# A change to a kernel

A Trainium2 kernel in raw Bass. Each change is traced through the code before it is run; then its result is given, and at the end why.

## The inputs

From the reference program:

~~~python
D_MODEL = 1024
BATCH = 1
SEQ = 512
DEPTH = 2
N_MIXERS = 2
N_A_LAYERS = (DEPTH + 1) // 2
N_B_LAYERS = DEPTH // 2
HG_EXPAND = 128
HG_HEADS = D_MODEL // HG_EXPAND
HG_KDIM = HG_EXPAND
HG_VDIM = D_MODEL // HG_HEADS
HG_CHUNK = 32
ATT_HEAD_DIM = 128
ATT_HEADS = D_MODEL // ATT_HEAD_DIM
DILATED_GROUPS = ((128, 1), (512, 4), (2048, 16))
N_GROUPS = len(DILATED_GROUPS)
ATT_QKV_COLS = N_GROUPS * 3 * ATT_HEADS * ATT_HEAD_DIM
ROPE_THETA = 500000.0
ROPE_DIM = ATT_HEAD_DIM // 4
D_FF = -(-(8 * D_MODEL) // (3 * 256)) * 256
NORM_EPS = 1e-6
ATT_HEADS_2 = 8
ATT_KV_HEADS = 2
ATT_HEAD_DIM_2 = 64
ATT_GROUP = ATT_HEADS_2 // ATT_KV_HEADS
WINDOW = 128
ATT_BLOCK = 128
ROPE_DIM_2 = ATT_HEAD_DIM_2 // 4
M_HEADS = 4
M_QK_DIM = 64
M_V_DIM = 128
M_CHUNK = 64
D_FF_2 = 4 * D_MODEL
EPS = 1e-6
ATT_Q_W = ATT_HEADS_2 * ATT_HEAD_DIM_2
ATT_KV_W = ATT_KV_HEADS * ATT_HEAD_DIM_2
M_QK_W = M_HEADS * M_QK_DIM
M_V_W = M_HEADS * M_V_DIM
D_IN = sum(IN_WIDTHS)
def setup_inputs(seed=0):
    out = dict(first_inputs(seed))
    for name, value in second_inputs(seed + 1).items():
        if name != "x":
            out[name + "_2"] = value
    return out
def setup_inputs(seed=0):
    import zlib
    import numpy as np
    out = dict(_drawn_inputs(seed))
    spreads = {}
    factors = {'norm_mix_2': 6.487,
     'att_q_norm_2': 8.0,
     'att_k_norm_2': 8.0,
     'att_sinks_2': 34.363,
     'm_head_norm_2': 8.0,
     'norm_ffn_2': 3.713}
    for name, (base, spread) in spreads.items():
        noise = np.random.default_rng([zlib.crc32(name.encode()), seed]).standard_normal(out[name].shape)
        drawn = base * np.exp(spread * noise) if base else spread * noise
        out[name] = jnp.asarray(drawn.astype(out[name].dtype))
    for name, factor in factors.items():
        out[name] = (out[name] * factor).astype(out[name].dtype)
    return out
~~~

## The kernel

This version passes the check below. Parts that the changes do not touch are left out, as marked.

~~~python
import concourse.bass as bass
import numpy as np
from concourse import mybir
from contextlib import ExitStack
F32 = mybir.dt.float32
F32R = mybir.dt.float32r
BF16 = mybir.dt.bfloat16
U16 = mybir.dt.uint16
I32 = mybir.dt.int32
ACT = mybir.ActivationFunctionType
ALU = mybir.AluOpType
AX = mybir.AxisListType.X
P = 128
S = 512
D = 1024
KT = D // P
TB = S // P
NEG = -1.0e30
EPS = 1e-6
HG_HEADS, HG_CHUNK = 8, 32
# ... lines 21 to 25 left out
SW_HEADS, SW_DIM = 8, 64
M_HEADS, M_CHUNK, M_DK = 4, 64, 64
FF2 = 4096
Z = {"q_a": 0, "k_a": 512, "v_a": 640, "q_m": 768, "k_m": 1024, "v_m": 1280, "o_m": 1792, "if": 2304, "gate": 2312}
ADA_BLOCKS = 12
ADA_FIRST = 4
SLOTS = 3
def constants():
# ... lines 34 to 39 left out
    mask32 = (s // HG_CHUNK == c // HG_CHUNK) & (s <= c)
# ... lines 41 to 50 left out
    first = {k: np.asarray(v, np.float32) for k, v in f.items()}
# ... lines 52 to 67 left out
    second = {k: np.asarray(v, np.float32) for k, v in g.items()}
# ... lines 69 to 96 left out
class Counts:
    def __init__(self, eng):
        self.eng, self.seen, self.given = eng, {}, {}
    def take(self, sem, n=1):
        self.seen[sem] = self.seen.get(sem, 0) + n
        self.eng.wait_ge(sem, self.seen[sem])
    def skip(self, sem, n):
        self.seen[sem] = self.seen.get(sem, 0) + n
    def at(self, sem):
        return self.seen.get(sem, 0)
    def give(self, ins, sem, n=1):
        ins.then_inc(sem, n)
        self.given[sem] = self.given.get(sem, 0) + n
    def made(self, sem, n):
        self.given[sem] = self.given.get(sem, 0) + n
    def own(self, sem):
        self.eng.wait_ge(sem, self.given[sem])
def gemm_plan():
    plan, order = {}, []
    def add(name, blocks, ktiles, evictor):
        chunks = -(-ktiles // 4)
        order.append(name)
        plan[name] = dict(blocks=blocks, chunks=chunks, ktiles=ktiles, evictor=evictor)
    def ffn1(l):
# ... lines 121 to 130 stand in the diff
    for p in range(4):
        add(f"at_qk{p}", 3, KT, "act")
    add("at_out", 2, KT, "dve")
    ffn1(1)
    for l in range(2):
# ... lines 136 to 152 left out
def build(nc, a, out, where1, where2, where3, stop=None):
    plan, order, n_chunks = gemm_plan()
# ... lines 155 to 158 left out
    def sb(name, shape, dt=F32, stack=None):
        return (stack or ctx).enter_context(nc.sbuf_tensor(name, shape, dt))
    def sem(name):
        return ctx.enter_context(nc.semaphore(name))
    with ctx:
        hT = sb("hT", [P, KT, S])
        yT = sb("yT", [P, KT, S])
        u_hi, u_lo = sb("u_hi", [P, KT, S], F32R), sb("u_lo", [P, KT, S], F32R)
        w_hi = [sb(f"w_hi{i}", [P, 4, 512], F32R) for i in range(SLOTS)]
        with ExitStack() as room:
            raw = [sb(f"raw{i}", [P, 4, 512], F32, room) for i in range(SLOTS)]
        w_lo = [sb(f"w_lo{i}", [P, 4, 512], F32R) for i in range(SLOTS)]
        tmp = sb("tmp", [P, 8, S])
# ... lines 172 to 179 stand in the diff
            sel4, selk = sb("sel4", [P, 512], F32, room), sb("selk", [P, 2, P], F32, room)
        ada_raw = sb("ada_raw", [P, 2, 4, 512])
        ada_room = ExitStack()
        acc, mask32 = sb("acc", [P, 512], F32, ada_room), sb("mask32_sb", [P, P], F32, ada_room)
        with ExitStack() as room:
            hg_q, hg_f, hg_g = (sb(n, [P, 8, S], F32, room) for n in ("hg_q", "hg_f", "hg_g"))
            hg_v = sb("hg_v", [P, TB, D], F32, room)
            decay = sb("decay", [P, HG_HEADS, S // HG_CHUNK], F32, room)
# ... lines 188 to 210 left out
        hg_state = yT[:, 0:4, :].rearrange("p a (b c) -> p (a b) c", c=P)
# ... lines 212 to 220 left out
        G = ctx.enter_context(nc.psum_tensor("G", [P, 4, 512], F32))
        X = ctx.enter_context(nc.psum_tensor("X", [P, 4, 512], F32))
        s_raw = [sem(f"raw_landed{i}") for i in range(SLOTS)]
        s_hi, s_lo = sem("w_hi_ready"), sem("w_lo_ready")
        s_inner, s_tile = sem("inner_chunk_used"), sem("tile_summed")
        s_free = {"act": sem("act_freed_tile"), "dve": sem("dve_freed_tile")}
        s_in, s_con, s_con2 = sem("inputs_landed"), sem("masks_landed"), sem("rope_tables_landed")
        s_ada, s_ada_first = [sem("ada_landed0"), sem("ada_landed1")], sem("first_ada_landed1")
        s_astep, s_asum, s_mod = sem("ada_product_added"), sem("ada_summed"), sem("mod_ready")
        s_dve, s_act = sem("dve_order"), sem("act_order")
        s_sq, s_sqd, s_std = sem("square_ready"), sem("square_summed"), sem("std_ready")
        s_diag, s_spread = sem("rstd_on_diagonal"), sem("rstd_spread")
        s_yout, s_ysum, s_rstd = sem("half_y_copied"), sem("half_y_summed"), sem("rstd_ready")
        s_part, s_first, s_acc, s_mix = sem("half_tile_summed"), sem("first_square_ready"), sem("first_squares_added"), sem("mix_ready")
        s_h, s_n, s_uhi, s_u = sem("h_tile_ready"), sem("normed_tile_ready"), sem("u_hi_ready"), sem("u_ready")
        s_silu, s_ff, s_fhi, s_fr = sem("silu_ready"), sem("hidden_ready"), sem("hidden_hi_ready"), sem("hidden_split")
# ... lines 237 to 244 stand in the diff
        ws = {k: sem("window_" + k) for k in ("q_squares", "k_squares", "q_sums", "k_sums", "q_std", "k_std", "q_scaled", "q_rotated", "k_rotated", "k_spread", "k_ready",
                                              "scores", "maximum", "weights", "normalized", "transposed", "copied", "output", "done", "sinks")}
        s_gate = sem("gates_ready")
        at = {k: sem("attention_" + k) for k in ("rotated", "scores", "maximum", "weights", "transposed", "copied",
                                                 "output", "scaled", "output_transposed", "done")}
        s_rope1, s_res, s_out = sem("first_rope_done"), sem("result_ready"), sem("result_written")
# ... lines 251 to 260 left out
        LBC, HNG, MHN = 104, 112, 120
        NMIX, NFFN, QN, KN = 64, 80, 96, 98
        A1, C1, A2, C2 = 0, 8, 16, 24
        blk = lambda j: slice(j * P, (j + 1) * P)
# ... lines 265 to 287 left out
        def z_ended(T):
            if not 8 <= T - 1 < Z_TICKS:
                return None
            kind, b, s, m = z_tick(T - 1)
# ... lines 292 to 297 left out
            return 62 + 4 * h
        def heads_at(T, after):
            return [h for h in range(M_HEADS) if head_start(h) + after == T]
        def keys_of(i):
# ... lines 302 to 313 stand in the diff
        HEADS = set(TAILS.values())
        half = [slice(0, 256), slice(256, 512)]
        def half_tile(hf, m):
            return G[:, 2 * hf + m // 2, (m % 2) * 256:(m % 2) * 256 + 256]
# ... lines 318 to 344 left out
        def wait_used(eng, c):
            name, b, s = where_chunk[c]
            g = plan[name]
            if s < g["chunks"] - 1:
                eng.wait_ge(s_inner, g["inner0"] + b * (g["chunks"] - 1) + s + 1)
            else:
                eng.wait_ge(s_tile, g["t0"] + 4 * b + 4)
# ... lines 352 to 359 stand in the diff
                return one(a["attn_w_out"][0])
            if name == "at_v":
                return [(0, rows(a["attn_w_in"][0])[:, :, (b // 2) * 3 * D + 2 * D + (b % 2) * 512:][:, :, 0:512])]
            if name.startswith("at_qk"):
# ... lines 364 to 473 left out
        def _(act):
            n = Counts(act)
            sc = nc.scalar
            def split(name, b, s):
                g = plan[name]
                c = g["c0"] + b * g["chunks"] + s + 2
                if c >= n_chunks:
                    return
                slot = c % SLOTS
                act.wait_ge(s_raw[slot], landed(c))
                nk, w = extent(c)
                sc.copy(w_hi[slot][:, 0:nk, 0:w], raw[slot][:, 0:nk, 0:w]).then_inc(s_hi, 1)
            def linear(name, evict, after=None, bs=None):
                g = plan[name]
                for b in bs or blocks(name):
                    for s in range(g["chunks"] - 1):
                        split(name, b, s)
                    evict(g, b)
                    split(name, b, g["chunks"] - 1)
                    if after:
                        after(b)
            def evicted(g, b, m, *instructions):
                act.wait_ge(s_tile, b * 4 + (g["t0"] + m + 1))
                for f in instructions[:-1]:
                    f()
                instructions[-1]().then_inc(s_free["act"], 1)
# ... lines 500 to 517 left out
                    act.wait_ge(s_tile, g["t0"] + 4 + 2 * i + 2)
# ... lines 519 to 532 left out
                        act.wait_ge(s_tile, g["t0"] + m + 1)
# ... lines 534 to 670 left out
            def split_tiles(src, hi, s_done, ready=None):
                for k in range(KT):
                    if ready:
                        ready(k)
                    n.give(sc.copy(hi[:, k, :], src[:, k, :]), s_done)
# ... lines 676 to 678 left out
            for s in range(2):
                act.wait_ge(s_raw[s], 32)
                sc.copy(w_hi[s][:, :, :], raw[s][:, :, :]).then_inc(s_hi, 1)
            sc.sem_inc(s_free["act"], 4)
            def first_norm(l, q, ready, src):
                norm(ready, src)
                to_u(lambda k: mix[:, 32 * l + 16 * q + k:32 * l + 16 * q + k + 1],
# ... lines 686 to 712 stand in the diff
                    act.wait_ge(at["transposed"], t + 1)
                    nb, pt = w0 // P, att_pt[t % 2]
                    if i < TB - 1:
                        sc.copy(pt[:, 0:w0], X[:, 2, 0:w0])
                        ins = sc.copy(pt[0:32 * (i + 1), w0:w0 + 256], X[0:32 * (i + 1), 2, w0:w0 + 256])
# ... lines 718 to 720 left out
                for t in att_at(T, 1):
# ... lines 722 to 724 left out
                    sc.activation(att_p[t % 2][:, 0:w], X[:, t % 2, 0:w], ACT.Exp, bias=stat[:, c + 1:c + 2], scale=ATT_SCALE,
                                  accum_out=stat[:, c + 2:c + 3]).then_inc(at["weights"], 1)
                for t in att_at(T, 7):
                    if t % TB == TB - 1:
                        h = t // TB
                        act.wait_ge(at["output_transposed"], h + 1)
                        sc.copy(yT[:, h, :].rearrange("p (i a r) -> p i a r", i=TB, r=4), X[:, 3, :].rearrange("p (i r a) -> p i a r", i=TB, r=4)).then_inc(at["done"], 1)
# ... lines 732 to 748 left out
                    act.wait_ge(s_tile, plan["at_out"]["t0"])
# ... lines 750 to 771 left out
            def window(T, l):
# ... lines 773 to 776 left out
                for u in win_at(T, 1):
                    c = 12 * (u % 2)
                    n.take(ws["maximum"])
                    for a_ in range(2):
                        sc.activation(win_p[u % 2][:, 256 * a_:256 * a_ + 256], X[:, a_, 0:256], ACT.Exp,
                                      bias=stat[:, c + 2 + a_:c + 3 + a_], scale=SW_DIM ** -0.5, accum_out=stat[:, c + 4 + a_:c + 5 + a_])
# ... lines 783 to 829 left out
            def z_ticks(l):
                z_freed[0] = plan[f"z{l}"]["mine"] + 20
                for T in range(8, Z_TICKS):
# ... lines 833 to 838 left out
                        act.wait_ge(s_tile, plan[f"br{l}"]["t0"])
# ... lines 840 to 843 left out
                    if ended is not None and ended[0] != "br":
                        kind, b, m = ended
                        z_evict(l, kind, b, m)
                    kind, b, s, m = z_tick(T)
# ... lines 848 to 854 left out
            def z_evict(l, kind, b, m):
# ... lines 856 to 872 left out
                elif m < 2:
                    evicted(g, b, m, lambda: sc.copy(z_om[:, 2 + m, :], G[:, m, :]))
                else:
                    evicted(g, b, m, lambda: sc.activation(z_if[:, m - 2, :], G[0:4, m, :], ACT.Identity, bias=gbias[:, 2 * l + m - 2:2 * l + m - 1]))
# ... lines 877 to 897 stand in the diff
                    def gates(g, b):
                        for m in range(2):
                            act.wait_ge(s_tile, b * 4 + (g["t0"] + m + 1))
                            act.wait_ge(s_free["dve"], b * 4 + (g["mine"] - 1 + m))
                            sc.activation(fold(silu_g[:, m, :]), summed_tile(name, b, m), ACT.Silu).then_inc(s_silu, 1)
                        for m in range(2):
                            act.wait_ge(s_free["dve"], b * 4 + (g["mine"] + 3 + m))
                            sc.copy(hid_hi[:, b * 2 + m, :], hid_f[:, m, :]).then_inc(s_fhi, 1)
# ... lines 906 to 948 left out
        def _(dve):
            n = Counts(dve)
            v = nc.vector
            tt, ts, stt = v.tensor_tensor, v.tensor_scalar, v.scalar_tensor_tensor
            def link(ins):
                n.give(ins, s_dve)
                n.own(s_dve)
            def split(name, b, s):
                g = plan[name]
                c = g["c0"] + b * g["chunks"] + s + 2
                if c >= n_chunks:
                    return
                slot = c % SLOTS
                dve.wait_ge(s_hi, c + 1)
                nk, w = extent(c)
                tt(w_lo[slot][:, 0:nk, 0:w], raw[slot][:, 0:nk, 0:w], w_hi[slot][:, 0:nk, 0:w].bitcast(F32), ALU.subtract).then_inc(s_lo, 1)
            def linear(name, evict, after=None, bs=None):
                g = plan[name]
                for b in bs or blocks(name):
                    ada = ada_index(name, b)
                    for s in range(g["chunks"] - 1):
                        split(name, b, s)
                    if ada is not None:
                        ada_products(ada)
                    evict(g, b)
                    if ada is not None:
                        ada_add(ada)
                    split(name, b, g["chunks"] - 1)
                    if after is not None:
                        after(b)
            def evicted(g, b, m, f):
                dve.wait_ge(s_tile, b * 4 + (g["t0"] + m + 1))
# ... lines 981 to 988 stand in the diff
                        dve.wait_ge(s_ada_first, i * 16 + 16)
                    else:
                        dve.wait_ge(s_ada[1], i * 16 + (16 - 16 * ADA_FIRST))
                    for k in range(4):
                        c = cond[:, 4 * s + k:4 * s + k + 1]
                        if s == k == 0:
                            ins = ts(acc[:, :], ada_raw[:, 0, 0, :], c, None, ALU.mult)
                        else:
                            dve.wait_ge(s_astep, i * 8 + (4 * s + k))
                            ins = stt(acc[:, :], ada_raw[:, s, k, :], c, acc[:, :], ALU.mult, ALU.add)
                        ins.then_inc(s_astep, 1)
            def ada_add(i):
                dve.wait_ge(s_asum, i + 1)
                tt(mod[:, bass.ds(i * 4, 4)], X[:, 3, 0:4], cols_a[:, bass.ds(i * 4, 4)], ALU.add).then_inc(s_mod, 1)
# ... lines 1003 to 1017 left out
            def split_lo(src, hi, lo, s_done):
                for k in range(KT):
                    n.take(s_done)
                    n.give(tt(lo[:, k, :], src[:, k, :], hi[:, k, :].bitcast(F32), ALU.subtract), s_u)
            parts = [0]
            def boundary(name):
                g = plan[name]
                s0 = g["chunks"] - 2
                c0, summed = residual(name), name.startswith("ffn_out")
# ... lines 1027 to 1048 left out
                def reciprocal(hf):
                    n.take(s_std)
                    j = slice(2 * hf, 2 * hf + 2)
                    n.give(v.reciprocal(rstd[:, 1, j], rstd[:, 0, j]), s_rstd)
                def scaled(hf, i):
# ... lines 1054 to 1070 left out
                        dve.wait_ge(s_tile, g["t0"] + 4 + 2 * i + 2)
# ... lines 1072 to 1081 left out
                        dve.wait_ge(s_tile, g["t0"] + 4 + 2 * i + 2)
# ... lines 1083 to 1087 left out
                def normed(hf, k):
# ... lines 1089 to 1172 left out
            def mixing(l, q):
                m0, c0, g0 = 48 * l + 24 * q, 32 * l + 16 * q, 32 * l + 16 * q
                stt(mix[:, c0:c0 + 8], mod[:, m0 + 8:m0 + 16], 1.0, cols_b[:, g0:g0 + 8], ALU.add, ALU.mult)
                return stt(mix[:, c0 + 8:c0 + 16], mod[:, m0 + 16:m0 + 24], 1.0, cols_b[:, g0 + 8:g0 + 16], ALU.add, ALU.mult)
# ... lines 1177 to 1193 left out
            for s in range(2):
                dve.wait_ge(s_hi, s + 1)
                tt(w_lo[s][:, :, :], raw[s][:, :, :], w_hi[s][:, :, :].bitcast(F32), ALU.subtract).then_inc(s_lo, 1)
            ada_add(0)
            for i in range(1, ADA_FIRST):
                ada_products(i)
                if i == 1:
                    norm_tail()
                ada_add(i)
# ... lines 1203 to 1263 stand in the diff
                c_a = float(np.float32(6.28125))
                c_b = float((np.array([two_pi - c_a], np.float32).view(np.uint32) & np.uint32(0xFFFFF000)).view(np.float32)[0])
                c_c = float(np.float32(two_pi - c_a - c_b))
                magic = float(1.5 * 2 ** 23)
# ... lines 1268 to 1406 left out
            def k_end(h):
                pr = h // 2
                for j in range(TB):
                    ins = ts(tmp[:, 3, blk(j)], z_km[:, j, pr * P:(pr + 1) * P], mcol[:, 16 + 4 * j + h:17 + 4 * j + h], None, ALU.mult)
                n.give(ins, ms["k_end"])
# ... lines 1412 to 1458 left out
            def z_ticks(l):
                for T in range(8, Z_TICKS):
# ... lines 1461 to 1471 left out
                    kind, b, s, m = z_tick(T)
# ... lines 1473 to 1487 left out
            def copy_out(g, b):
                for m in range(4):
                    evicted(g, b, m, lambda: v.tensor_copy(yT[:, b * 4 + m, :], G[:, m, :]))
            def add_out(dst):
                def f(g, b):
                    for m in range(4):
# ... lines 1494 to 1506 stand in the diff
                        mixing(1, 0)
                        n.give(mixing(1, 1), s_mix)
                    elif name in ("at_out", "ffn_out11"):
                        v.sem_inc(s_mix, 1)
# ... lines 1511 to 1513 left out
                elif name.startswith("ffn_in"):
                    l, hf = int(name[-2]), int(name[-1])
                    fr, fhi, silu = n.at("fr"), n.at("fhi"), n.at("silu")
                    def product(g, b):
                        for m in range(2):
                            dve.wait_ge(s_silu, b * 2 + (silu + m + 1))
                            v.sem_inc(s_free["dve"], 1)
# ... lines 1521 to 1523 left out
                        for m in range(2):
                            dve.wait_ge(s_fhi, b * 2 + (fhi + m + 1))
                            dve.wait_ge(s_free["dve"], b * 4 + (g["mine"] + 3 + m))
                            tt(hid_lo[:, b * 2 + m, :], hid_f[:, m, :], hid_hi[:, b * 2 + m, :].bitcast(F32), ALU.subtract).then_inc(s_fr, 1)
# ... lines 1528 to 1580 left out
        def _(pe):
            n = Counts(pe)
            mm, tr = nc.tensor.matmul, nc.tensor.transpose
            def linear(name, x_hi, x_lo, tiles=None, x0=lambda b: 0, after=None, tick=None):
                g = plan[name]
                other = "dve" if g["evictor"] == "act" else "act"
                if name not in HEADS and name != "at_out":
                    pe.wait_ge(s_free[other], g["other"])
                for b in blocks(name):
                    if name in HEADS and b == 0:
                        head(name, x_hi, x_lo, tiles)
                    elif name in TAILS and b == 1:
                        tail(name, x_hi, x_lo)
                    else:
                        plain(name, b, x_hi, x_lo, tiles, x0, range(1 if name == "at_out" and b == 0 else 0, g["chunks"]), tick=tick)
                    ada = ada_index(name, b)
                    if ada is not None:
                        ada_sum(ada)
                    if after is not None:
                        after(b)
            OUT_TICKS = (100, 102, 104, 106)
            def plain(name, b, x_hi, x_lo, tiles, x0, chunks, ms=range(4), tick=None):
                g = plan[name]
                for s in chunks:
# ... lines 1605 to 1608 left out
                    for m in ms:
# ... lines 1610 to 1616 left out
                        for part in (spec if isinstance(spec, list) else [None]):
                            for k in range(nk):
# ... lines 1619 to 1622 left out
                                for iw, ix in PASSES:
                                    first = kk == 0 and (iw, ix) == (0, 0) and (part is None or part is spec[0])
# ... lines 1625 to 1717 left out
            def head(name, x_hi, x_lo, tiles):
                g = plan[name]
                other = "dve" if g["evictor"] == "act" else "act"
                kind = kind_before[name]
# ... lines 1722 to 1773 left out
            def ada_sum(i):
                pe.wait_ge(s_astep, i * 8 + 8)
                if not isinstance(i, int) or i > 0:
                    pe.wait_ge(s_mod, i)
                for q in range(4):
                    ins = mm(X[:, 3, q:q + 1], acc[:, blk(q)], ones[:, 0:1], start=True, stop=True, skip_group_check=True)
                ins.then_inc(s_asum, 1)
# ... lines 1781 to 1793 left out
            def transposes(out_bank, src, count, sem_, dst0=0):
                for j in range(count):
                    ins = tr(out_bank[:, blk(dst0 + j)], src(j), ident)
                if sem_ is not None:
                    n.give(ins, sem_)
                return ins
# ... lines 1800 to 1802 left out
            for k in range(KT):
                if k == 4:
                    n.take(s_h, 1)
                transposes((G if k < 4 else X)[:, k % 4, :], lambda j: x_view[:, j, blk(k)], TB, p2d)
            n.take(s_h, 7)
            ada_sum(0)
# ... lines 1809 to 1849 stand in the diff
                    pe.wait_ge(at["scaled"], t + 1)
                    if i == 0 and h:
                        pe.wait_ge(at["done"], h)
                    ins = tr(X[:, 3, blk(i)], att_o[t % 2], ident)
                    if i == TB - 1:
                        ins.then_inc(at["output_transposed"], 1)
                for t in att_at(T, 0):
# ... lines 1857 to 1861 left out
                    if t >= 2:
                        pe.wait_ge(at["scaled"], t - 1)
# ... lines 1864 to 2019 left out
            def u_ready():
                operand[name] = (s_u, n.at(s_u))
                n.skip(s_u, KT * (2 if name in HEADS else 1))
            n.skip(s_fr, 2)
            fr = [0]
            def token_tiles(b, m):
# ... lines 2026 to 2028 left out
            def z_tiles(b, m):
# ... lines 2030 to 2032 left out
                    return [(m, (0, 512), (0, 512))]
                if b == 3 and m < 2:
                    return [(2 * m + j, (0, 256), (256 * j, 256 * j + 256)) for j in range(2)]
                if b == 4 and m >= 2:
# ... lines 2037 to 2051 stand in the diff
                    if hf == 0:
                        u_ready()
                    linear(name, u_hi, u_lo)
                    operand[f"ffn_out{l}{hf}"] = (s_fr, n.at(s_fr))
                    n.skip(s_fr, FF1_TILES[hf])
# ... lines 2057 to 2098 left out
def make(nc, inputs, stop=None):
    first, second, m = constants()
# ... lines 2101 to 2118 left out
~~~

## The check

Each version is built for the chip and then run in the instruction-level simulator with its race detector on. The run must end, and the outputs must be finite and agree with the reference within bounds. A version can fail by a data race, a semaphore race, a deadlock, NaN or inf, wrong values, a read of memory that it has not written, or a refusal by the build. The simulator fills memory that was never written with NaN and refuses most reads of bytes that still belong to an earlier tile.

## Change 1, to the kernel above

~~~diff
--- before.py
+++ after.py
@@ -121,10 +121,7 @@
         for half, n in enumerate(FF1_TILES):
             add(f"ffn_in{l}{half}", n // 2, KT, "dve")
             add(f"ffn_out{l}{half}", 2, n, "dve")
-    add("hg_q", 2, KT, "act")
-    add("hg_f", 2, KT, "act")
-    add("hg_v", 2, KT, "act")
-    add("hg_g", 2, KT, "act")
+    add("hg", 8, KT, "act")
     add("hg_out", 2, KT, "dve")
     ffn1(0)
     add("at_v", 6, KT, "act")
@@ -172,8 +169,9 @@
         con1 = sb("con1", [P, max(v[1] for v in where1.values())])
         cols_a, cols_b = sb("cols_a", [P, P]), sb("cols_b", [P, P])
         mod, mix, cond, lbc = sb("mod", [P, 96]), sb("mix", [P, 64]), sb("cond", [P, KT]), sb("lbc", [P, 3, KT])
-        sinks, gbias, stat = sb("sinks", [P, 16]), sb("gbias", [4, 4]), sb("stat", [P, 24])
-        rstd = sb("rstd", [P, 3, TB])
+        sinks, stat = sb("sinks", [P, 16]), sb("stat", [P, 24])
+        last_columns = sb("rstd_and_gate_bias", [P, 16])
+        rstd, gbias = last_columns[:, 0:3 * TB].rearrange("p (a j) -> p a j", a=3), last_columns[0:M_HEADS, 12:16]
         with ExitStack() as room:
             masks = sb("masks", [P, max(v[1] for v in where3.values())], U16, room)
             cosT, sinT = sb("cosT", [P, S], F32, room), sb("sinT", [P, S], F32, room)
@@ -237,8 +235,8 @@
         d2p, d2a = sem("dve_made_for_pe"), sem("dve_made_for_act")
         a2d, a2p = sem("act_made_for_dve"), sem("act_made_for_pe")
         p2d, p2a = sem("pe_made_for_dve"), sem("pe_made_for_act")
-        hs = {k: sem("hgrn_" + k) for k in ("scores", "masked", "k_end", "k_end_transposed", "k_end_copied", "updates",
-                                            "states", "output", "squares", "std", "normed", "transposed", "done")}
+        hs = {k: sem("hgrn_" + k) for k in ("logs", "sums", "decays", "ready", "scores", "masked", "k_end", "k_end_transposed", "k_end_copied", "updates",
+                                            "states", "output", "squares", "std", "normed", "transposed", "scaled", "done")}
         ms = {k: sem("mlstm_" + k) for k in ("softplus", "rows", "rows_exp", "columns", "columns_copied", "k_transposed", "k_copied", "exponents", "weights_exp",
                                              "q_alone", "k_end", "scores", "decay", "weights", "q_decayed", "updates", "states",
                                              "output", "squares", "variance", "std", "normed", "transposed", "done")}
@@ -302,12 +300,22 @@
             return (i - 1, i) if i else (0,)
         def m_bank(c):
             return (2, c // 2) if c % 2 else (c // 6, c // 2 % 3)
-        def decay_heads(name, b):
-            first = {"hg_f": -2, "hg_v": 2, "hg_g": 6}[name] + 2 * b
-            return range(first, first + 2) if 0 <= first < HG_HEADS else ()
+        HG, HG_TICKS = (("q", 0), ("f", 0), ("v", 0), ("f", 1), ("q", 1), ("v", 1), ("g", 0), ("g", 1)), 64
+        HG_LOGS, HG_SCANS, HG_EXPS, HG_READY = ((17, 18), (33, 35)), (19, 20, 36, 37), (20, 21, 37, 38), (21, 22, 41, 42)
+        HG_ADA = {ADA_FIRST: (1, 2, 4), ADA_FIRST + 1: (5, 6, 8), ADA_FIRST + 2: (9, 10, 12), ADA_FIRST + 3: (13, 14, 16),
+                  ADA_FIRST + 4: (17, 18, 20), ADA_FIRST + 5: (26, 27, 28), ADA_FIRST + 6: (31, 32, 33), ADA_FIRST + 7: (44, 45, 46)}
+        def hg_start(h):
+            return 24 + 5 * h if h < 4 else 31 + 4 * h
+        def hg_back(h):
+            return hg_start(h) + (7 if 4 <= h < 7 else 5)
+        def hg_at(T, after):
+            return [h for h in range(HG_HEADS) if hg_start(h) + after == T]
+        def hg_pair(ticks, T):
+            return range(2 * ticks.index(T), 2 * ticks.index(T) + 2) if T in ticks else ()
+        def hg_landed(kind, h):
+            return plan["hg"]["mine"] + 4 * HG.index((kind, h // 4)) + h % 4 + 1
         def ada_index(name, b):
-            first = {"hg_q": ADA_FIRST, "hg_f": ADA_FIRST + 2, "hg_v": ADA_FIRST + 4, "hg_g": ADA_FIRST + 6,
-                     "ffn_in00": ADA_FIRST + 7, "ffn_out00": ADA_FIRST + 13, "ffn_in01": ADA_FIRST + 15}
+            first = {"ffn_in00": ADA_FIRST + 7, "ffn_out00": ADA_FIRST + 13, "ffn_in01": ADA_FIRST + 15}
             return first[name] + b if name in first and (name, b) != ("ffn_in00", 0) else None
         TAILS = {"hg_out": "ffn_in00", "ffn_out01": "at_v", "at_out": "ffn_in10", "ffn_out11": "z0",
                  "mo0": "ff_in00", "ff_out01": "z1", "mo1": "ff_in10"}
@@ -352,8 +360,9 @@
         def source(name, s, b, k0, k1):
             rows = lambda w: w.rearrange("(t p) n -> p t n", p=P)[:, k0:k1, :]
             one = lambda w, n=512, off=0: [(0, rows(w)[:, :, bass.ds(b * 512 + off, n)])]
-            if name in ("hg_q", "hg_f", "hg_v", "hg_g"):
-                return one(a["hgrn_w_in"][0], off=D * ("hg_q", "hg_f", "hg_v", "hg_g").index(name))
+            if name == "hg":
+                kind, hf = HG[b]
+                return [(0, rows(a["hgrn_w_in"][0])[:, :, bass.ds(D * "qfvg".index(kind) + 512 * hf, 512)])]
             if name == "hg_out":
                 return one(a["hgrn_w_out"][0])
             if name == "at_out":
@@ -686,27 +695,61 @@
                      lambda k: mod[:, 48 * l + 24 * q + k:48 * l + 24 * q + k + 1])
             def h_ready(k):
                 n.take(s_h)
-            def hgrn_sigmoids(name, b):
-                for h in decay_heads(name, b):
-                    if h == 0:
-                        act.wait_ge(s_free["act"], plan["hg_f"]["mine"] + 8)
-                    else:
-                        n.take(d2a)
-                    sc.activation(tmp[:, 0, :], hg_f[:, h, :], ACT.Sigmoid)
-                    n.give(sc.activation(tmp[:, 1, :], hg_f[:, h, :], ACT.Sigmoid, scale=-1.0), a2d)
-            def hgrn():
-                for h in range(-1, HG_HEADS + 1):
-                    if h + 1 < HG_HEADS:
-                        n.take(hs["k_end_transposed"])
-                        n.give(sc.copy(tmp[:, 1, :], G[:, 1, :]), hs["k_end_copied"])
-                    if 0 <= h < HG_HEADS:
-                        n.take(hs["output"])
-                        for j in range(TB):
-                            ins = sc.activation(tmp[:, 4, blk(j)], G[:, 2, blk(j)], ACT.Square, accum_out=stat[:, j:j + 1])
-                        n.give(ins, hs["squares"])
-                        n.own(hs["squares"])
-                        n.give(sc.activation(rstd[:, 0, :], stat[:, 0:TB], ACT.Sqrt, bias=EPS, scale=1.0 / P), hs["std"])
-                n.take(hs["done"], HG_HEADS)
+            def hgrn(T):
+                Dc, Di = (lambda h: hg_g[:, h % 4, :]), (lambda h: hg_g[:, 4 + h % 4, :])
+                for hf in range(2):
+                    four = slice(4 * hf, 4 * hf + 4)
+                    if T == HG_LOGS[hf][0]:
+                        if hf:
+                            n.take(hs["ready"], 4)
+                        act.wait_ge(s_free["act"], hg_landed("f", 4 * hf + 3))
+                        n.give(sc.activation(yT[:, 4:8, :], hg_f[:, four, :], ACT.Sigmoid, scale=-1.0), s_act)
+                        n.own(s_act)
+                        n.give(sc.activation(hg_f[:, four, :], hg_f[:, four, :], ACT.Sigmoid), s_act)
+                    elif T == HG_LOGS[hf][1]:
+                        n.own(s_act)
+                        for h in range(4 * hf, 4 * hf + 4):
+                            n.give(sc.activation(hg_f[:, h, :], hg_f[:, h, :], ACT.Ln, scale=lbc[:, 1, h:h + 1], bias=lbc[:, 0, h:h + 1]), hs["logs"])
+                for h in hg_pair(HG_EXPS, T):
+                    n.take(hs["sums"])
+                    sc.activation(Dc(h), hg_f[:, h, :], ACT.Exp)
+                    n.give(sc.activation(Di(h), hg_f[:, h, :], ACT.Exp, scale=-1.0), hs["decays"])
+                for h in [h for h in range(HG_HEADS) if hg_back(h) == T]:
+                    n.take(hs["transposed"])
+                    n.give(sc.activation(hg_q[:, h, :], X[:, 1, :], ACT.Identity, scale=cols_a[:, HNG + h:HNG + h + 1]), hs["scaled"])
+                for h in hg_at(T, 0):
+                    n.take(hs["k_end_transposed"])
+                    n.give(sc.copy(tmp[:, 1, :], X[:, 3, :]), hs["k_end_copied"])
+                for h in hg_at(T, 3):
+                    n.take(hs["output"])
+                    for j in range(TB):
+                        ins = sc.activation(tmp[:, 4, blk(j)], X[:, 0, blk(j)], ACT.Square, accum_out=stat[:, j:j + 1])
+                    n.give(ins, hs["squares"])
+                    n.own(hs["squares"])
+                    n.give(sc.activation(rstd[:, 0, :], stat[:, 0:TB], ACT.Sqrt, bias=EPS, scale=1.0 / P), hs["std"])
+            def hg_evict(b, m):
+                kind, hf = HG[b]
+                if kind == "q":
+                    evicted(plan["hg"], b, m, lambda: sc.activation(hg_q[:, 4 * hf + m, :], G[:, m, :], ACT.Silu))
+                elif kind == "f":
+                    evicted(plan["hg"], b, m, lambda: sc.copy(hg_f[:, 4 * hf + m, :], G[:, m, :]))
+                elif kind == "v":
+                    evicted(plan["hg"], b, m, lambda: sc.copy(hg_v[:, m, 512 * hf:512 * hf + 512], G[:, m, :]))
+                else:
+                    if (hf, m) == (0, 0):
+                        n.take(hs["ready"], 4)
+                    evicted(plan["hg"], b, m, lambda: sc.activation(hg_g[:, 4 * hf + m, :], G[:, m, :], ACT.Silu))
+            def hg_ticks():
+                for T in range(HG_TICKS + 1):
+                    hgrn(T)
+                    if T and (T - 1) % 8 // 4 == 1:
+                        hg_evict((T - 1) // 8, (T - 1) % 4)
+                    if T < HG_TICKS and T % 4 == 2:
+                        split("hg", T // 8, T % 8 // 4)
+                act.wait_ge(s_tile, plan["hg_out"]["t0"])
+                for k in range(KT):
+                    n.take(hs["done"])
+                    n.give(sc.copy(u_hi[:, k, :], hg_g[:, k, :]), s_uhi)
             def attention(T):
                 for t in att_at(T, 2):
                     i, w0 = t % TB, att_width(t % TB)[0]
@@ -877,21 +920,8 @@
             first_norm(0, 0, h_ready, hT)
             for name in order:
                 l = int(name[-2]) if name.startswith(("ffn", "ff_")) else 0
-                if name == "hg_q":
-                    linear(name, lambda g, b: [evicted(g, b, m, lambda: sc.activation(hg_q[:, b * 4 + m, :], G[:, m, :], ACT.Silu)) for m in range(4)])
-                elif name == "hg_f":
-                    linear(name, lambda g, b: [evicted(g, b, m, lambda: sc.copy(hg_f[:, b * 4 + m, :], G[:, m, :])) for m in range(4)],
-                           after=lambda b: hgrn_sigmoids("hg_f", b))
-                elif name == "hg_v":
-                    linear(name, lambda g, b: [evicted(g, b, m, lambda: sc.copy(hg_v[:, m, bass.ds(b * 512, 512)], G[:, m, :])) for m in range(4)],
-                           after=lambda b: hgrn_sigmoids("hg_v", b))
-                elif name == "hg_g":
-                    linear(name, lambda g, b: [evicted(g, b, m, lambda: sc.activation(hg_g[:, b * 4 + m, :], G[:, m, :], ACT.Silu)) for m in range(4)],
-                           after=lambda b: hgrn_sigmoids("hg_g", b))
-                    n.made(s_free["act"], plan["hg_g"]["mine"] + 8)
-                    n.own(s_free["act"])
-                    hgrn()
-                    split_tiles(hg_g, u_hi, s_uhi)
+                if name == "hg":
+                    hg_ticks()
                 elif name in TAILS:
                     norm_tail(name)
                 elif name.startswith("ffn_in"):
@@ -981,8 +1011,8 @@
                 f().then_inc(s_free["dve"], 1)
             def nothing(g, b):
                 pass
-            def ada_products(i):
-                for s in range(2):
+            def ada_products(i, parts=range(2)):
+                for s in parts:
                     if s == 0:
                         dve.wait_ge(s_ada[0], i * 16 + 16)
                     elif isinstance(i, int) and i < ADA_FIRST:
@@ -1203,61 +1233,79 @@
             dve.wait_ge(s_mod, ADA_FIRST)
             link(stt(mix[:, 0:8], mod[:, 8:16], 1.0, cols_b[:, 0:8], ALU.add, ALU.mult))
             to_u(hT)
-            def hgrn_decays(name, b):
-                F, K, F1, Dc, Di = (tmp[:, i, :] for i in (2, 1, 3, 4, 5))
-                for h in decay_heads(name, b):
-                    if h == 0:
-                        link(v.memset(F1, 0.0))
-                    n.take(a2d)
-                    ts(F, tmp[:, 0, :], lbc[:, 1, h:h + 1], lbc[:, 0, h:h + 1], ALU.mult, ALU.add)
-                    link(ts(K, K, lbc[:, 1, h:h + 1], None, ALU.mult))
-                    link(v.tensor_copy(F1[:, ::HG_CHUNK], F[:, ::HG_CHUNK]))
-                    link(v.memset(F[:, ::HG_CHUNK], 0.0))
-                    link(v.tensor_tensor_scan(Dc, F, F1, 0.0, ALU.mult, ALU.add))
-                    v.reciprocal(Di, Dc)
-                    v.tensor_copy(decay[:, h, :], Dc[:, HG_CHUNK - 1::HG_CHUNK])
-                    link(tt(hg_q[:, h, :], hg_q[:, h, :], Dc, ALU.mult))
-                    link(tt(hg_f[:, h, :], K, Di, ALU.mult))
-                    if h < HG_HEADS - 1:
-                        v.sem_inc(d2a, 1)
-                        n.made(d2a, 1)
-            def hgrn():
-                dve.wait_ge(s_free["act"], plan["hg_g"]["mine"] + 8)
+            def hgrn(T):
                 chunks = lambda t: t.rearrange("p (n c) -> p n c", c=HG_CHUNK)
                 by4 = lambda t: t.rearrange("p (j c) -> p j c", j=TB)
-                def k_end(h):
+                if T == HG_LOGS[0][0]:
+                    link(v.memset(tmp[:, 6, :], 1.0))
+                    link(v.memset(tmp[:, 6, ::HG_CHUNK], 0.0))
+                for h in hg_pair(HG_SCANS, T):
+                    n.take(hs["logs"])
+                    n.give(v.tensor_tensor_scan(hg_f[:, h, :], tmp[:, 6, :], hg_f[:, h, :], 0.0, ALU.mult, ALU.add), hs["sums"])
+                for h in hg_pair(HG_READY, T):
+                    Dc, Di = hg_g[:, h % 4, :], hg_g[:, 4 + h % 4, :]
+                    n.take(hs["decays"])
+                    dve.wait_ge(s_free["act"], hg_landed("q", h))
+                    v.tensor_copy(decay[:, h, :], Dc[:, HG_CHUNK - 1::HG_CHUNK])
+                    tt(hg_q[:, h, :], hg_q[:, h, :], Dc, ALU.mult)
+                    n.give(stt(hg_f[:, h, :], yT[:, 4 + h % 4, :], lbc[:, 1, h:h + 1], Di, ALU.mult, ALU.mult), hs["ready"])
+                for h in hg_at(T, 0):
+                    n.take(hs["scores"])
+                    n.give(tt(by4(tmp[:, 2 + h % 2, :]), by4(X[:, 2, :]), mask32[:, :].unsqueeze(1).broadcast_to([P, TB, P]), ALU.mult), hs["masked"])
+                for h in hg_at(T, 1):
+                    n.take(hs["updates"])
+                    link(v.tensor_copy(hg_state[:, 1, :], X[:, 0, 0:P]))
+                    for c in range(1, 15):
+                        ins = stt(hg_state[:, c + 1, :], hg_state[:, c, :], decay[:, h, c:c + 1], X[:, c % 4, blk(c // 4)], ALU.mult, ALU.add)
+                        if c < 14:
+                            link(ins)
+                    n.give(ins, hs["states"])
+                for i, (first, second, summed) in HG_ADA.items():
+                    if T in (first, second):
+                        ada_products(i, (0,) if T == first else (1,))
+                for h in hg_at(T, 4):
+                    n.take(hs["std"])
+                    link(v.reciprocal(rstd[:, 1, :], rstd[:, 0, :]))
+                    if h:
+                        n.take(hs["transposed"])
+                    n.give(tt(by4(tmp[:, 5, :]), by4(X[:, 0, :]), rstd[:, 1, :].unsqueeze(2).broadcast_to([P, TB, P]), ALU.mult), hs["normed"])
+                for h in hg_at(T, -1):
                     if h:
                         n.take(hs["k_end_transposed"])
-                    n.give(tt(chunks(tmp[:, 0, :]), chunks(hg_f[:, h, :]),
-                              decay[:, h, :].unsqueeze(2).broadcast_to([P, 16, HG_CHUNK]), ALU.mult), hs["k_end"])
-                k_end(0)
-                for h in range(-1, HG_HEADS + 1):
-                    if 0 <= h < HG_HEADS:
-                        n.take(hs["updates"])
-                        link(v.tensor_copy(hg_state[:, 1, :], X[:, 0, 0:P]))
-                        for c in range(1, 15):
-                            ins = stt(hg_state[:, c + 1, :], hg_state[:, c, :], decay[:, h, c:c + 1],
-                                      X[:, c % 4, blk(c // 4)], ALU.mult, ALU.add)
-                            if c < 14:
-                                link(ins)
-                        n.give(ins, hs["states"])
-                    if h + 1 < HG_HEADS:
-                        n.take(hs["scores"])
-                        n.give(tt(by4(tmp[:, 2 + (h + 1) % 2, :]), by4(G[:, 0, :]),
-                                  mask32[:, :].unsqueeze(1).broadcast_to([P, TB, P]), ALU.mult), hs["masked"])
-                    if h + 2 < HG_HEADS:
-                        k_end(h + 2)
-                    if h >= 1:
-                        n.take(hs["transposed"])
-                        n.give(stt(hg_g[:, h - 1, :], G[:, 3, :], cols_a[:, HNG + h - 1:HNG + h], hg_g[:, h - 1, :],
-                                   ALU.mult, ALU.mult), hs["done"])
-                    if 0 <= h < HG_HEADS:
-                        n.take(hs["std"])
-                        link(v.reciprocal(rstd[:, 1, :], rstd[:, 0, :]))
-                        n.give(tt(by4(tmp[:, 5, :]), by4(G[:, 2, :]), rstd[:, 1, :].unsqueeze(2).broadcast_to([P, TB, P]), ALU.mult),
-                               hs["normed"])
+                    n.own(hs["ready"])
+                    n.give(tt(chunks(tmp[:, 0, :]), chunks(hg_f[:, h, :]), decay[:, h, :].unsqueeze(2).broadcast_to([P, 16, HG_CHUNK]), ALU.mult),
+                           hs["k_end"])
+                for i, (first, second, summed) in HG_ADA.items():
+                    if T == summed:
+                        ada_add(i)
+            def hg_gated(h):
+                n.take(hs["scaled"])
+                dve.wait_ge(s_free["act"], hg_landed("g", h))
+                n.give(tt(hg_g[:, h, :], hg_q[:, h, :], hg_g[:, h, :], ALU.mult), hs["done"])
+            def hg_lower(k):
+                n.take(s_uhi)
+                n.give(tt(u_lo[:, k, :], hg_g[:, k, :], u_hi[:, k, :].bitcast(F32), ALU.subtract), s_u)
+            def hg_ticks():
+                for T in range(HG_TICKS):
+                    hgrn(T)
+                    if T == 47:
+                        dve.wait_ge(s_mod, ADA_BLOCKS)
+                        mixing(0, 0)
+                        n.give(mixing(0, 1), s_mix)
+                    elif T == 57:
+                        for h in range(4):
+                            hg_gated(h)
+                    if T % 4 == 3:
+                        split("hg", T // 8, T % 8 // 4)
+                for h in range(4, 7):
+                    hg_gated(h)
                 n.own(hs["done"])
-                split_lo(hg_g, u_hi, u_lo, s_uhi)
+                for k in range(4):
+                    hg_lower(k)
+                hg_gated(7)
+                n.own(hs["done"])
+                for k in range(4, KT):
+                    hg_lower(k)
             def rope_tables():
                 n.take(s_con, 64)
                 two_pi = 2 * np.pi
@@ -1494,13 +1542,8 @@
                         evicted(g, b, m, lambda: tt(dst[:, b * 4 + m, :], dst[:, b * 4 + m, :], G[:, m, :], ALU.add))
                 return f
             for name in order:
-                if name in ("hg_q", "hg_f", "hg_v", "hg_g"):
-                    linear(name, nothing, after=None if name == "hg_q" else lambda b: hgrn_decays(name, b))
-                    if name == "hg_g":
-                        dve.wait_ge(s_mod, ADA_BLOCKS)
-                        mixing(0, 0)
-                        n.give(mixing(0, 1), s_mix)
-                        hgrn()
+                if name == "hg":
+                    hg_ticks()
                 elif name in TAILS:
                     if name == "ffn_out01":
                         dve.wait_ge(s_mod, 24)
@@ -1809,41 +1852,47 @@
             norm()
             for i in range(1, ADA_FIRST):
                 ada_sum(i)
-            def hgrn():
-                pe.wait_ge(s_free["act"], plan["hg_g"]["mine"] + 8)
-                for h in range(-1, HG_HEADS + 1):
-                    if 0 <= h < HG_HEADS:
-                        n.take(hs["k_end_copied"])
-                        for c in range(15):
-                            r = slice(32 * (c % 4), 32 * (c % 4) + 32)
-                            ins = mm(X[:, c % 4, blk(c // 4)], tmp[r, 1, blk(c // 4)], hg_v[r, c // 4, blk(h)],
-                                     start=True, stop=True, skip_group_check=True)
-                        n.give(ins, hs["updates"])
-                    if h >= 1:
-                        n.take(hs["normed"])
-                        if h >= 2:
-                            n.take(hs["done"])
-                        transposes(G[:, 3, :], lambda j: tmp[:, 5, blk(j)], TB, hs["transposed"])
-                    if h + 1 < HG_HEADS:
-                        if h >= 0:
-                            n.take(hs["masked"])
-                        for j in range(TB):
-                            ins = mm(G[:, 0, blk(j)], hg_f[:, h + 1, blk(j)], hg_q[:, h + 1, blk(j)], start=True, stop=True, skip_group_check=True)
-                        n.give(ins, hs["scores"])
-                        n.take(hs["k_end"])
-                        transposes(G[:, 1, :], lambda j: tmp[:, 0, blk(j)], TB, hs["k_end_transposed"])
-                    if 0 <= h < HG_HEADS:
-                        n.take(hs["states"])
-                        if h == HG_HEADS - 1:
-                            n.take(hs["masked"])
-                        for j in range(TB):
-                            mm(G[:, 2, blk(j)], tmp[:, 2 + h % 2, blk(j)], hg_v[:, j, blk(h)], start=j == 0, stop=False, skip_group_check=True)
-                        for c in range(1, 16):
-                            r = slice(32 * (c % 4), 32 * (c % 4) + 32)
-                            ins = mm(G[r, 2, blk(c // 4)], hg_q[:, h, 32 * c:32 * c + 32], hg_state[:, c, :],
-                                     start=False, stop=c == 15, skip_group_check=True, tile_position=(0, 32 * (c % 4)))
-                        n.give(ins, hs["output"])
-                n.take(hs["done"])
+            def hgrn(T):
+                for h in hg_at(T, 0):
+                    n.take(hs["ready"])
+                    for j in range(TB):
+                        ins = mm(X[:, 2, blk(j)], hg_f[:, h, blk(j)], hg_q[:, h, blk(j)], start=True, stop=True, skip_group_check=True)
+                    n.give(ins, hs["scores"])
+                    n.take(hs["k_end"])
+                    pe.wait_ge(s_mod, max(i for i, t in HG_ADA.items() if t[2] < T) + 1)
+                    transposes(X[:, 3, :], lambda j: tmp[:, 0, blk(j)], TB, hs["k_end_transposed"])
+                for h in hg_at(T, 1):
+                    n.take(hs["k_end_copied"])
+                    n.take(hs["masked"])
+                    if h:
+                        pe.wait_ge(hs["normed"], h)
+                    back = sum(hg_back(e) < T for e in range(HG_HEADS))
+                    if back:
+                        pe.wait_ge(hs["scaled"], back)
+                    if h % 4 == 0:
+                        pe.wait_ge(s_free["act"], hg_landed("v", h + 3))
+                    for c in range(15):
+                        r = slice(32 * (c % 4), 32 * (c % 4) + 32)
+                        ins = mm(X[:, c % 4, blk(c // 4)], tmp[r, 1, blk(c // 4)], hg_v[r, c // 4, blk(h)],
+                                 start=True, stop=True, skip_group_check=True)
+                    n.give(ins, hs["updates"])
+                for h in hg_at(T, 3):
+                    n.take(hs["states"])
+                    for j in range(TB):
+                        mm(X[:, 0, blk(j)], tmp[:, 2 + h % 2, blk(j)], hg_v[:, j, blk(h)], start=j == 0, stop=False, skip_group_check=True)
+                    for c in range(1, 16):
+                        r = slice(32 * (c % 4), 32 * (c % 4) + 32)
+                        ins = mm(X[r, 0, blk(c // 4)], hg_q[:, h, 32 * c:32 * c + 32], hg_state[:, c, :],
+                                 start=False, stop=c == 15, skip_group_check=True, tile_position=(0, 32 * (c % 4)))
+                    n.give(ins, hs["output"])
+                for h in [h for h in range(HG_HEADS) if hg_back(h) == T]:
+                    n.take(hs["normed"])
+                    transposes(X[:, 1, :], lambda j: tmp[:, 5, blk(j)], TB, hs["transposed"])
+                for i, (first, second, summed) in HG_ADA.items():
+                    if T == summed:
+                        ada_sum(i)
+            def hg_tiles(b, m):
+                return [(m, (0, 512), (0, 512))] if HG[b][0] == "v" else None
             def attention(T):
                 for t in att_at(T, 6):
                     h, i = divmod(t, TB)
@@ -2037,15 +2086,13 @@
                     return (256 + 4 * (m - 2), 260 + 4 * (m - 2))
                 return None
             for name in order:
-                if name in ("hg_q", "hg_f", "hg_v", "hg_g"):
-                    if name == "hg_q":
-                        u_ready()
-                    linear(name, u_hi, u_lo, token_tiles if name == "hg_v" else None)
-                    if name == "hg_g":
-                        hgrn()
-                elif name in ("hg_out", "at_out"):
-                    if name == "hg_out":
-                        u_ready()
+                if name == "hg":
+                    u_ready()
+                    linear(name, u_hi, u_lo, hg_tiles, tick=hgrn)
+                elif name == "hg_out":
+                    u_ready()
+                    linear(name, u_hi, u_lo, tick=lambda t: hgrn(HG_TICKS + t))
+                elif name == "at_out":
                     linear(name, u_hi, u_lo)
                 elif name.startswith("ffn_in"):
                     l, hf = int(name[-2]), int(name[-1])
~~~

### Trace

1. The diff in order.
- Plan: four entries of 2 blocks become `hg` with 8 blocks, KT=8, so 2 chunks each.
- SBUF: `rstd` and `gbias` become views of `last_columns` [P,16].
- `hs` gains logs, sums, decays, ready, scaled: 5 more semaphores.
- Helpers: `HG`, tick tables, `hg_start`, `hg_back`, `hg_landed`; `ada_index` loses the hg names.
- `source`: weight columns by kind.
- ACT: `hgrn(T)`, `hg_evict`, `hg_ticks`. DVE: `ada_products` parts, `hgrn(T)`, `hg_gated`, `hg_lower`, `hg_ticks`. PE: `hgrn(T)` in X, with ticks carried into `hg_out`.

2. Space. `rstd` was 12 fp32 and `gbias` 4, that is 48+16 bytes; the new tensor has 64 bytes. No growth. `last_columns[0:M_HEADS, 12:16]` is 4 by 4, as before. The view `(a j)` with a=3 gives [P,3,4]. Closed.

3. Weight order. HG is q0 f0 v0 f1 q1 v1 g0 g1; the old offsets were q, f, v, g times D, and `"qfvg".index(kind)` gives the same. Block width is 512 and the half is `512 * hf`. Closed.

4. Start ticks. h=0..3: 24, 29, 34, 39. h=4..7: 47, 51, 55, 59. Back ticks: 29, 34, 39, 44, then 54, 58, 62, and h=7 at 64. Outputs at start+3: 27, 32, 37, 42, 50, 54, 58, 62. The last back tick is T=64, which is `hgrn(HG_TICKS + t)` at t=0 on PE, T=64 on ACT (`range(HG_TICKS + 1)`), and the product on DVE at start+4=63.

5. Activation of f. f0 is block 1, ticks 8-15; summed tiles leave at ACT T-1=12..15, so T=13..16. Logs at 17: `hg_landed("f",3)` = mine+4+3+1 = mine+8, done. f1 is block 3, evicted T=29..32; logs at 33 wait `hg_landed("f",7)` = mine+16. Closed. Evictions occur where `(T-1)%8//4 == 1`, m=(T-1)%4, which fits chunk 1 of each block.

6. yT[:,4:8] holds sigmoid(-f), and hg_state is `yT[:, 0:4]`; these are disjoint. At T=33 ACT rewrites yT[:,4:8]. Its readers are the DVE `stt` of h=0..3 that give `ready`; ACT does `n.take(hs["ready"], 4)` first. Closed. Ready for 0,1 comes at 21, for 2,3 at 22; both precede 33 on DVE.

7. hg_g scratch. Dc uses slots 0-3, Di slots 4-7. Exps at 37 rewrite slots 0-3 and 4-7 after the same take of 4 at T=33, so the reads of h=0..3 by `v.tensor_copy(decay...)`, the q product and the `stt` must be done. Only the last `stt` of each head increments. Does `ready` for h imply the two earlier DVE instructions are complete? DVE is strict FIFO in the skill's account, so an increment from a later instruction covers the earlier reads. Heads h=4..7 map to the same slots. g0 evictions: block 6, T=53..56, begins with `n.take(hs["ready"], 4)`, total 8, and heads 4-7 become ready at 41, 42. Closed.

8. Is `decay`/`hg_q` visible to same-engine readers? DVE at T=start-1 does `n.own(hs["ready"])` before reading `decay` and `hg_f`. For h=0, T=23, given is 4. For h=1, T=28, also 4. For h=4, T=46, given is 8. The T+1 state chain reads `decay` later. Closed.

9. The mask `tmp[:,6,:]`. At T=17 memset 1.0 then the strided 0.0, both linked. Scan: state = mask*state + log f: at chunk starts it restarts with log f, so the result is the cumulative log. exp gives the product including the first f. The old code had F zeroed at starts and F1 holding F there, the same recurrence. Decay at position 31 of each chunk agrees. The `stt` gives sigmoid(-f)*lbc1*Di, as before: K times Di. The scan writes hg_f over its own data1 input, element by element at the same address; a scan has two tensor streams, so no 2-port mode splits it. Does anything overwrite tmp[:,6] before T=37? The new code uses tmp 0,1,2,3,4,5. `ada_products` uses `acc`. Closed.

10. Logs take. T=19 pair (0,1), T=20 (2,3), 36 (4,5), 37 (6,7): `logs` is given per head at 18 and 35 in order. `own(s_act)` at 18 covers the Sigmoid to Ln read-after-write. Input to Ln is f*lbc1+lbc0 as before. Deadlock candidates: ACT HG_EXPS at 20 takes sums of 0,1 from DVE T=19, at 21 sums of 2,3 from DVE T=20. DVE at 21 takes decays 0,1. Forward only. Closed.

11. DVE ready needs q: `hg_landed("q",h)`. q0 is block 0. For h=4,5 at T=41: q1 is block 4, evicted by ACT at T=37..40. Closed. To reach 41, ACT needs the back work of head 2 and the start work of head 3, both at 39.

12. One head on PE, h=0, T=24: `n.take(hs["ready"])` once per head. Scores for head 0 go to X[:,2], k_end transpose to X[:,3]. X[:,3] also holds ADA sums; `pe.wait_ge(s_mod, ...)`. For T=24 the entries with t[2]<24 are keys 4..8 (sums at 4,8,12,16,20), so it waits s_mod 9; ada_add(8) makes 9. For T=29, key 9 (28) gives 10. T=34: key 10 (33) gives 11. T=47: key 11 (46) gives 12. Closed.

13. ADA sum against X[:,3] readers. At PE T=28, `ada_sum(9)` writes X[:,3,0:4]. Head 0's updates in X[:,3] at T=25 are read by the DVE state chain at T=25; PE took `states` at T=27. Closed. T=33: after head 1 (29; states at 32), closed. T=46: head 3 (39, states 42), closed. Next, acc: `ada_products(9)` first part is at DVE T=26, and the PE `ada_sum(8)` is at 20, with `ada_add(8)` at DVE T=20 waiting `s_asum`. Closed. DVE products second part at T=27, sum at 28. DVE order within the tick: add(i) at summed follows products. Closed for (44,45,46).

14. Deadlock across ADA and k_end: DVE T=28 does k_end(1) then `ada_add(9)`, which needs PE `ada_sum(9)` at T=28. PE at 28 needs `back` work only. T=33: DVE k_end(2) takes `k_end_transposed` of head 1, PE T=29. Then the add. DVE T=46: k_end(4) takes the transpose of head 3, PE T=39. For T=23: h=0 takes none. Counting: heads 1..7 take 7. Head h at start-1 needs transposes 0..h-1. Closed.

15. X[:,2] and X[:,3] reuse at the next start: head 1 at T=29 writes X[:,2]; its last reader is the head 0 state chain (`states`, taken at 27). Closed. X[:,1] at back: PE transposes write X[:,1] at start+5, after `n.take(hs["normed"])`; the earlier updates there were read before `states`. PE at T=30 for head 1 writes all X: waits `normed` 1 for X[:,0] and `scaled` with `back` = heads with hg_back<30, which is 1. PE reads X[:,0] by ACT Square too: `normed` follows `std`, which follows the squares. For h=4, T=48: back = 4, heads 0-3. h=5, T=52: hg_back(4)=54, back=4. So head 4's normed is still in tmp[:,5], not in X; PE waits normed 5. DVE gives normed(4) at T=51. Closed. h=6, T=56: back(4)=54, so 5. h=7, T=60: 58 gives 6. At T=62: back(6), output(7) in that tick.

16. Order inside T=54 on PE: output of head 5 at start+3=54, written to X[:,0]; then the transposes of head 4 to X[:,1]. `n.take(hs["states"])` for head 5 precedes, so X[:,1] is read. Then DVE at T=55 normed(5) takes `transposed` of head 4 before overwriting tmp[:,5]. Takes are one per h>0, and head 5 needs 5 transposed (0..4). At T=43 head 3: 3 transposed, done at 39. At T=63, head 7: 7 transposed, last at 62. Closed.

17. ACT at T=54: it takes `transposed` before `output`; PE emits output(5) first, then transposed(4). No cycle, since PE does not wait on ACT between them: output(5) needs `states` of DVE T=52. Could PE start head 5's output in X[:,0] while ACT reads? Head 4's `normed` was awaited at T=52. Closed. The copy target `hg_q[:,h]`: ACT writes at back; readers are PE output(h) and scores(h), completed before `normed`. Closed. DVE's read of hg_q(h) preceded ready.

18. PSUM same bank between engines. X[:,1] at T=54-55: ACT reads for scaled(4), and PE next writes at T=55 scores(6) to X[:,2], then at 56 waits scaled 5. DVE reads X[:,0] for normed(5) at 55; PE at 56 waits normed 6. X[:,0] is read by ACT then DVE in order. Scores(6) in X[:,2] at 55 versus head 5: states taken. The DVE masked read of X[:,2] ends before updates (take masked). The ACT read of X[:,3] ends through `k_end_copied`. Closed.

19. tmp[:,1] is rewritten by ACT at start h+1, after `k_end_transposed(h+1)`, later on PE than updates(h). tmp[:,2+h%2] is rewritten two heads on; closed. tmp[:,0]: k_end takes the preceding transpose. tmp[:,4] ACT only: Square scratch written by ACT repeatedly, no reader. stat read through own(squares); the next Square rewrites stat[:,j] on ACT after it takes output(h+1), which follows PE's wait on normed, and normed follows the Sqrt's `std`. rstd[:,0] is rewritten by ACT at start+3 of the next head; the DVE reciprocal precedes `normed`, and output(h+1) follows PE's wait on normed. Closed.

20. State chain on hg_state: DVE writes for h+1 at start+1, with `updates(h+1)` after output(h) on PE, whose reads thus finished. hg_state[:,1..15]; index c+1 up to 15. yT use: 4 rows of 512 are 16 blocks. Closed. The chain of head 4's `sum` of a `link` keeps the last `ins` on hs["states"]; the last write is not read by DVE. Closed.

21. v arrival: v0 is block 2, evicted by T=24; v1 block 5 evicted T=45..48. PE head 0 at T=25 waits `hg_landed("v",3)` = mine+4*2+4. Head 4 at T=48 waits mine+24, needing ACT T=48's eviction of summed tile T-1=47. PE has run tick 47's matmuls when hgrn(48) is issued if the tick precedes the matmul. ACT T=48 needs `scaled` none. The value v rows 4..7 is `blk(h)`, 512*hf: right; and `hg_v[:, m, ...]` by token tile uses `hg_tiles`, v only, the same shape as z_tiles. Heads 0-3 read hg_v columns below 512 while ACT writes above. Closed.

22. PE matmul G tiles wait for freed tiles in a left-out part of `plain`, and that part already serves ticks of attention and z. DVE's share of `s_free`: hg is an "act" evictor, and the old entries were also. Chunk waits in ACT `split` at T%4==2 come at c+2, 16 chunks: T=2,6,...,62 with s=T%8//4. DVE splits at T%4==3. Both call 16 times. ACT split waits only the raw landing, and overwriting w_hi[slot] must be guarded: slot (c+2)%3 was used by chunk c-1. Formerly the split at s=0 of block b came after the previous block's evictions, so chunk c-1 was consumed. Now at T=2 of a block, was T-1 =1 tile of ACT evicted... At T=10 the split of c=2 writes chunk 4, slot 1, last used by chunk 1 (ticks 4-7). ACT evicted tick 7 at T=8, with `s_tile`, so chunk 1 is consumed. At T=14 it writes chunk 5, slot 2, last used by chunk 2 (ticks 8-11).

23. That case has no eviction between. What orders it is `s_raw[slot]`: the raw DMA for that chunk is issued behind `wait_used`, which waits `s_inner` of chunk c-1 where the SP queue uses it. and the copied chunk lands only then. Which engine calls it stands in a left-out part; the function has the `s_inner` branch for exactly a slot without eviction, so nothing printed turns this into a fault.

24. The end of the sequence. ACT at T=64 runs `hgrn(T)` first. `hg_back(7)` = 59+5 = 64, so it executes `n.take(hs["transposed"])` for the eighth time. Only afterwards does `hg_evict(7, 3)` free the last tile, bringing `s_free["act"]` to mine+32. On PE, transposed(7) is given by `hgrn(HG_TICKS + t)` at t=0, inside `linear("hg_out", ...)`.

25. What precedes that tick on PE? `linear` begins with `if name not in HEADS and name != "at_out": pe.wait_ge(s_free[other], g["other"])`. HEADS holds the values of TAILS; `hg_out` is a key, not a value, so the wait runs. Its evictor is "dve", so `other` is "act". The computation of `g["other"]` is left out, but this wait is what protects G from the other evictor, so it must include all 32 hg tiles; `hg_landed` counts the last, tile 63, as mine+32.

26. Is there another route? PE waits for ACT's 32nd eviction. ACT waits for transposed(7). PE gives it only at tick 64, reached through `plain` after that wait. The hg linear covers 8*2*4 = 64 ticks, 0..63. DVE's normed(7) at T=63 is done and cannot help. The cycle closes on every schedule. `at_out` is exempted from the wait by name; `hg_out` is not.

27. Weighing. The scan, exponents, banks and ADA sums close. The certain fault is the PE and ACT cycle at the entry of `hg_out`; its one unseen element is the value of `g["other"]`. The forecast is a deadlock.

Verdict before the run: it deadlocks (chance of passing: 14 in 100).

### Result

The version deadlocked.

~~~text
DeadlockException: Deadlock detected!
simulate(): machine quiescent with 11 timeline(s) still parked — deadlock:
  Core 0: ACT waits for PE, PE waits for ACT.
  The program has branches, so an instruction said to be still to come may never run.
  Core 0: ACT is stuck at I-1219 (Activation, kernel.py:719): hgrn_transposed (Sem161) is 7 and must be >= 8. PE I-9511 (Matmult, kernel.py:1839) would add 1, but comes 4 instructions after I-9507, where PE is stuck.
  Core 0: PE is stuck at I-9507 (EventSemaphore, just before kernel.py:1839): act_freed_tile (Sem107) is 35 and must be >= 36. ACT I-1221 (Activation, kernel.py:741) would add 1, but comes 1 instruction after I-1219, where ACT is stuck; 208 more instructions would add to it.
  Core 0: DVE is stuck at I-4404 (TensorTensor, kernel.py:1287): u_hi_ready (Sem134) is 8 and must be >= 9. ACT I-1224 (TensorCopy, kernel.py:752) would add 1, but comes 3 instructions after I-1219, where ACT is stuck; 159 more instructions would add to it.
~~~

## Trying a fix

Steps 24 to 26 found it: ACT holds `hgrn_transposed` at 7 of 8, PE holds `act_freed_tile` at 35 of 36, so `mine` is 4. A repair must free tile 63 before that take; ACT's loop allows this without dropping the wait guarding G.

~~~diff
--- before.py
+++ after.py
@@ -742,7 +742,7 @@
             def hg_ticks():
                 for T in range(HG_TICKS + 1):
-                    hgrn(T)
                     if T and (T - 1) % 8 // 4 == 1:
                         hg_evict((T - 1) // 8, (T - 1) % 4)
+                    hgrn(T)
                     if T < HG_TICKS and T % 4 == 2:
                         split("hg", T // 8, T % 8 // 4)
~~~

At T=64 `hg_evict(7, 3)` now raises the count to 36 before the eighth take, so PE reaches its transposes. On earlier ticks an eviction needs PE's tick T-1, which needs ACT work of T-1 at most, and the `ready` takes keep their order, 33 before 53. The closing copies and `hg_lower` also run forward. The remaining risk is a hidden race where later tensors reuse the rooms, or accuracy of the Ln and Exp route. Chance of passing: 77 in 100.

The patched version passed the check.

The run confirms that freeing tile 63 first ends the cycle and that the finish it hid runs through; the patched version was not run on a chip. The patch cures the fault: both waits stay. It also swaps the order on the earlier eviction ticks, where only T=64 needed it, so ACT's `hgrn(T)` work there no longer goes ahead of that tick's eviction. Freeing tile 63 before the take is one repair, not the only one, as the "must" above has it: PE could also issue the transposes of tick 64, which write X and not G, before the entry wait of `hg_out`, with both waits kept.

## Why change 1 failed

Two in-order instruction streams deadlock when each has its wait, in program order, ahead of the increment that the other needs. Before the change, PE's HGRN work ended with `n.take(hs["done"])` before `linear` for `hg_out` was entered, so no HGRN work lay behind that entry wait. A chip would hang too: each engine runs its own instruction stream, and neither semaphore can move.

The trace in hindsight. The verdict before the run was right, and steps 24 to 26 decided it, with the actual pair of semaphores and the actual order.

Two side steps are false, though neither touches the verdict. Step 23 says of the split at T=14 that it "has no eviction between". ACT evicts the tile of tick 12 at T=13, after waiting on `s_tile`, and PE sums that tile after ticks 8-11, so an eviction does stand between chunk 2's use and the split. Step 14 says that PE at T=28 "needs `back` work only". No head has its back tick or its start + 1 there, and the waits printed for HGRN work at that tick are those of `ada_sum(9)`, on `s_astep` and `s_mod`; the conclusion that nothing cycles there still holds.

Two more steps slip in a detail, and their conclusions hold. In step 7 the exponentials at T=37 rewrite only slots 0, 1, 4 and 5; those at T=38 rewrite the other four. In step 15 the transposes of heads 4 to 6 come at start + 7, as step 4 counts them, and the engine that reads `X[:,0]` for the squares is ACT, not PE.

Step 25 inferred `g["other"]` because its computation is left out. The message settles the value that PE awaits: 36, which is the initial 4 plus 32 evictions. Step 22's account of G reuse and step 23's account of the weight slots rest partly on left-out lines; the deadlock itself does not test them. The patched version passed with those lines the same, so the check raised nothing there.

To carry over. When per-tick work is carried past the end of one linear into the next, check at that boundary tick whether an engine waits for the other's carried work before it issues the last eviction that the next linear's entry wait requires.
